# A change to a kernel

A Trainium2 kernel in Tile. Each change is traced through the code before it is run; then its result is given, and at the end why.

## The inputs

From the reference program:

~~~python
D_MODEL = 1024
BATCH = 1
SEQ = 512
DEPTH = 2
N_A_LAYERS = DEPTH // 2
N_B_LAYERS = DEPTH - N_A_LAYERS
N_DENSE_FFN = (DEPTH + 1) // 2
N_MOE_FFN = DEPTH // 2
S5_GROUP = 16
S5_GROUPS = D_MODEL // S5_GROUP
S5_STATE = 64
S5_DT_MIN = 1e-3
S5_DT_MAX = 1e-1
MLA_HEADS = 8
QK_NOPE = 128
QK_ROPE = 64
V_DIM = 128
Q_LORA = 256
KV_LORA = 128
ROPE_THETA = 10000.0
Q_BLOCK = 128
FFN_DIM = 2816
N_EXPERTS = 8
TOP_K = 2
EXPERT_DIM = 3584
ROUTE_BLOCK = 128
ALPHA = (2.0 * DEPTH) ** 0.25
BETA = (8.0 * DEPTH) ** -0.25
LN_EPS = 1e-5
RMS_EPS = 1e-6
kernel_name = 'yoco_s5_mla_moe_deepnorm'
~~~

The reference program's inputs, by name, type and shape:

~~~text
x: float32 [1, 512, 1024]
s5_lam_re: float32 [1, 64, 64]
s5_lam_im: float32 [1, 64, 64]
s5_log_step: float32 [1, 64]
s5_b_re: float32 [1, 64, 64, 16]
s5_b_im: float32 [1, 64, 64, 16]
s5_c_re: float32 [1, 64, 16, 64]
s5_c_im: float32 [1, 64, 16, 64]
s5_d: float32 [1, 1024]
s5_w_glu: float32 [1, 1024, 2048]
mla_q_w_a: float32 [1, 1024, 256]
mla_q_norm: float32 [1, 256]
mla_q_w_b: float32 [1, 256, 1536]
mla_o_w: float32 [1, 1024, 1024]
kv_w_a: float32 [1024, 192]
kv_norm: float32 [128]
kv_w_b: float32 [128, 2048]
ffn_w_in: float32 [1, 1024, 5632]
ffn_w_out: float32 [1, 2816, 1024]
moe_router: float32 [1, 1024, 8]
moe_w_in: float32 [1, 8, 1024, 7168]
moe_w_out: float32 [1, 8, 3584, 1024]
ln_g: float32 [2, 2, 1024]
ln_b: float32 [2, 2, 1024]
~~~

## The kernel

This version passes the check below. Parts that the changes do not touch are left out, as marked.

~~~python
import math
from contextlib import ExitStack
import concourse.bass as bass
import concourse.tile as tile
from concourse import mybir
F = mybir.dt.float32
R = mybir.dt.float32r
H = mybir.dt.float16
I32 = mybir.dt.int32
AF = mybir.ActivationFunctionType
OP = mybir.AluOpType
AX = mybir.AxisListType
D = 1024
KD = 8
SEQ = 512
TT = 4
G, NP, GC = 64, 64, 16
L = 8
NJ = SEQ // L
FFN = 2816
NF = FFN // 128
HEADS = 8
NE = 8
ED = 3584
CH = 256
NCH = ED // CH
CAPS = (168, 152, 144, 136, 132, 128, 124, 120)
PLAN = ((4,), (0, 7), (1, 6), (3,), (2, 5))
DUE = ((0, 7), (1, 6), (3, 2), (5,), ())
RANKS = [r for ph in PLAN for r in ph]
LAST = RANKS[-1]
TAIL = 10
WAIT = 4
LNE = 608
STEPS = [s.split() for s in "S0,m0 S1,Q0 m1,Q1,S2,m2 r0,e0 Q2,S3,m3 e1,Q3,,r2 n2 n3".split(",")]
MOE = [rc for ph in PLAN for rc in sorted(((r, c) for c in range(NCH) for r in ph),
       key=lambda rc: ((rc[1] + 0.5) * (1 - TAIL / NCH if ph == PLAN[-1] and rc[0] != LAST else 1), -rc[1]))]
ALPHA = math.sqrt(2.0)
NEG = -1.0e30
WS = 1024.0
XS = 16.0
HS = 16.0
GS = 16384.0
LNS = 608
RSQRT = 519526879.0
class Halves:
    def __init__(self, a, b):
        self.t = [a, b]
    def __getitem__(self, key):
        k = key[1]
        if isinstance(k, slice):
            return self.t[k.start // 4][(key[0], slice(k.start % 4, k.start % 4 + k.stop - k.start)) + key[2:]]
        return self.t[k // 4][(key[0], k % 4) + key[2:]]
class Stream:
    def __init__(self, k, chunks):
        self.k, self.chunks = k, chunks
        self.raw, self.out = {}, {}
        self.loaded = self.split = 0
    def load(self, upto, alloc=None):
        while self.loaded < min(upto, len(self.chunks)):
            i = self.loaded
            dst = alloc() if alloc else self.k.big.tile([128, 2048], F, name="raw", tag="r8", bufs=6)
            for ap, lo, hi, view in self.chunks[i]:
                d = dst[:, lo:hi]
                self.k.nc.sync.dma_start(view(d) if view else d, ap)
            self.raw[i] = dst
            self.loaded += 1
    def convert(self, upto, alloc=None, eng=None, scale=None):
        nc = self.k.nc
        eng = eng or nc.vector
        while self.split < min(upto, len(self.chunks)):
            i = self.split
            self.load(i + 1)
            n = max(c[2] for c in self.chunks[i])
            raw = self.raw.pop(i)[:, :n]
            if alloc:
                hi, lo = (t[:, :n] for t in alloc())
            else:
                w = self.k.wp.tile([128, 2, 2048], R, name="wf", tag="wf", bufs=2)
                hi, lo = w[:, 0, :n], w[:, 1, :n]
            parts = len(scale) if scale else 1
            for j in range(parts):
                c = slice(j * n // parts, (j + 1) * n // parts)
                if scale:
                    nc.scalar.activation(hi[:, c], raw[:, c], AF.Copy, scale=scale[j])
                    nc.vector.scalar_tensor_tensor(lo[:, c], raw[:, c], scale[j], hi[:, c].bitcast(F), op0=OP.mult,
                                                   op1=OP.subtract)
                else:
                    nc.scalar.activation(hi[:, c], raw[:, c], AF.Copy)
                    eng.tensor_sub(lo[:, c], raw[:, c], hi[:, c].bitcast(F))
            self.out[i] = (hi, lo)
            self.split += 1
    def get(self, i, ahead=True):
        self.convert(i + (2 if ahead else 1))
        self.load(i + (4 if ahead else 3))
        return self.out.pop(i)
class Kernel:
    def __init__(self, tc, A, out, dev=None):
        self.tc, self.nc, self.A, self.out = tc, tc.nc, A, out
        self.dev = dev or {}
        self.pools = []
    def pool(self, name, side, **kw):
        p = self.tc.alloc_tile_pool(name=name, bufs=1, side=side, **kw)
        self.pools.append(p)
        return p
    def close(self):
        for p in reversed(self.pools):
            if not p._released:
                p.release()
    def dump(self, name, ap):
        if name in self.dev.get("dump", {}):
            self.nc.sync.dma_start(self.dev["dump"][name], ap)
    def consts(self):
        nc = self.nc
        p = self.cp = self.pool("consts", "left")
        jp = p.tile([128, 128], I32, name="jp")
        nc.gpsimd.iota(jp, pattern=[[1, 128]], base=0, channel_multiplier=-1)
        self.ident = p.tile([128, 128], F, name="ident")
        nc.vector.tensor_scalar(self.ident, jp, 0.0, None, op0=OP.is_equal)
        self.identr = p.tile([128, 128], R, name="identr")
        nc.vector.tensor_scalar(self.identr, jp, 0.0, None, op0=OP.is_equal)
        self.identh = p.tile([128, 128], H, name="identh")
        nc.vector.tensor_scalar(self.identh, jp, 0.0, None, op0=OP.is_equal)
        self.maskr = p.tile([128, 128], R, name="maskr")
        nc.vector.tensor_scalar(self.maskr, jp, 0.0, NEG, op0=OP.is_gt, op1=OP.mult)
        self.before = p.tile([128, 128], H, name="before")
        nc.vector.tensor_scalar(self.before, jp, 0.0, None, op0=OP.is_gt)
        self.ones = p.tile([128, 128], H, name="ones")
        nc.vector.memset(self.ones, 1.0)
        self.sm = self.pool("small", "left")
    def small(self, shape, name, dtype=F, bufs=4):
        return self.sm.tile(shape, dtype, name=name, tag=name, bufs=bufs)
    def rsqrt(self, vs, mul, add):
        V = self.nc.vector
# ... lines 135 to 140 left out
        for _ in range(3):
            if n == 1:
                for v, h, y, t in w:
                    V.scalar_tensor_tensor(t, y, y, h, op0=OP.mult, op1=OP.mult)
            else:
                for v, h, y, t in w:
                    V.tensor_mul(t, y, y)
# ... lines 148 to 152 left out
    def load_gb(self, layer, which, eng=None):
        g = self.gbp.tile([128, 2, D], F, name="gb", tag="gb", bufs=1)
        for i, n in enumerate(("ln_g", "ln_b")):
            src = self.A[n][layer, which]
            (eng or self.nc.gpsimd).dma_start(g[:, i], bass.AP(tensor=src.tensor, offset=src.offset, ap=[[0, 128], [1, D]]))
        self.gb = g
        self.junk = self.gbp.tile([128, D], mybir.dt.bfloat16, name="junk", tag="junk", bufs=1)
    def ln(self, x, sums):
        m = self.ln_sq(x, sums)
        yield
        self.ln_norm([m])
        yield
        self.ln_gb(x)
        yield
    def ln_sq(self, x, sums):
        nc = self.nc
        V = nc.vector
        nm = self.small([128, 1], "ln_nm")
        if sums.shape[1] == 2:
            V.tensor_scalar(nm, sums[:, 0:1], sums[:, 1:2], -1.0 / D, op0=OP.add, op1=OP.mult)
        else:
            V.tensor_reduce(nm, sums, axis=AX.X, op=OP.add)
            V.tensor_scalar(nm, nm, -1.0 / D, None, op0=OP.mult)
        ss = self.small([128, 1], "ln_ss")
        nc.scalar.activation(self.junk, x, AF.Square, bias=nm, accum_out=ss)
        return x, nm, ss
    def ln_norm(self, ms):
        nc = self.nc
        rs = self.rsqrt([ss for _, _, ss in ms], 1.0 / D, 1e-5)
        nbs = [self.small([128, 1], "ln_nb") for _ in ms]
        for (x, nm, ss), r, nb in zip(ms, rs, nbs):
            nc.vector.tensor_mul(nb, nm, r)
        for (x, nm, ss), r, nb in zip(ms, rs, nbs):
            nc.scalar.activation(x, x, AF.Identity, scale=r, bias=nb)
    def ln_gb(self, x, cut=LNS):
        nc = self.nc
        g, b = self.gb[:x.shape[0], 0], self.gb[:x.shape[0], 1]
        for eng, c in ((nc.vector, slice(0, cut)), (nc.gpsimd, slice(cut, D)))[cut == 0:]:
            eng.tensor_mul(x[:, c], x[:, c], g[:, c])
            eng.tensor_add(x[:, c], x[:, c], b[:, c])
    def bank(self, name="ps"):
        return self.ps.tile([128, 512], F, name=name, tag="ps", bufs=8)
    def transpose_tt(self, src, tt):
        nc = self.nc
        for hf in range(2):
            p = self.bank()
            for i in range(4):
                k = hf * 4 + i
                nc.tensor.transpose(p[:, i * 128:(i + 1) * 128], src[:, k * 128:(k + 1) * 128], self.ident)
            pv = p.rearrange("p (k t) -> p k t", k=4)
            hi = self.xh[:, hf * 4:hf * 4 + 4, tt * 128:(tt + 1) * 128]
            nc.scalar.activation(hi, pv, AF.Copy)
            nc.vector.tensor_sub(self.xl[:, hf * 4:hf * 4 + 4, tt * 128:(tt + 1) * 128], pv, hi.bitcast(F))
    def warm(self, n):
        p = self.bank("warm").rearrange("p (a b) -> p a b", a=4)
        for _ in range(n):
            self.nc.tensor.matmul(p, self.identr, self.identr[:, None].to_broadcast([128, 4, 128]), start=True, stop=True)
    def mm3(self, out, lh, ll, rh, rl, first, last, **kw):
        mm = self.nc.tensor.matmul
        mm(out, lh, rh, start=first, stop=False, **kw)
        mm(out, lh, rl, start=False, stop=False, **kw)
        mm(out, ll, rh, start=False, stop=last, **kw)
    def glu_chunks(self):
        w = self.A["s5_w_glu"][0].rearrange("(k g r c) (v n) -> k r g c v n", k=4, r=2, c=GC, v=2)
        return [[(w[kp, r, :, :, v, q * 256:(q + 1) * 256], o + v * 256, o + (v + 1) * 256, None)
                 for kp in (k2, k2 + 1) for r in range(2) for v in range(2) for o in ((kp - k2) * 1024 + r * 512,)]
                for q in range(4) for k2 in (0, 2)]
    def glu_mms(self, acc, tt, kp, w):
        ts = slice(tt * 128, (tt + 1) * 128)
        for j in range(2):
            k = 2 * kp + j
            o = k % 4 * 512
            self.mm3(acc, self.xh[:, k, ts], self.xl[:, k, ts], w[0][:, o:o + 512], w[1][:, o:o + 512], k == 0, k == KD - 1)
    def glu_quarter(self, q, st, before=None):
        acc = [self.bank("glu") for _ in range(TT)]
        for kp in range(4):
            if kp % 2 == 0:
                w = st.get(2 * q + kp // 2, not before)
            if before:
                before(kp)
            for tt in range(TT):
                self.glu_mms(acc[tt], tt, kp, w)
                if kp == 3:
                    self.glu_evac(q, tt, acc[tt])
# ... lines 237 to 261 left out
    def glu_evac(self, q, tt, acc):
        nc = self.nc
        sg = self.tp.tile([128, 256], F, name="glu_s", tag="glu_s", bufs=2)
        nc.scalar.activation(sg, acc[:, 256:], AF.Sigmoid)
        nc.vector.tensor_mul(sg, acc[:, :256], sg)
        x = self.X[:, tt, q * 256:(q + 1) * 256]
        nc.vector.scalar_tensor_tensor(x, x, ALPHA, sg, op0=OP.mult, op1=OP.add, accum_out=self.lsum[:, tt, q:q + 1])
    def ffn_chunks(self):
        w = self.A["ffn_w_in"][0].rearrange("(k p) (v f) -> p k v f", p=128, v=2)
        c = []
        for f in range(NF):
            c.append([(w[:, :, v, f * 128:(f + 1) * 128], v * 1024, (v + 1) * 1024,
                       lambda d: d.rearrange("p (k f) -> p k f", k=KD)) for v in range(2)])
        w = self.A["ffn_w_out"][0].rearrange("(f p) d -> p f d", p=128)
        for f in range(0, NF, 2):
            c.append([(w[:, f:f + 2], 0, 2048, lambda d: d.rearrange("p (f d) -> p f d", f=2))])
        return c
    def ffn_in(self, st, first):
        for f in range(2):
            self.ffn_f(f, first[f], 0, 256)
            self.transpose_tt(self.X[:, 2 + f], 2 + f)
            st.convert(self.c_ffn + 3 + f)
        for f in range(2):
            self.ffn_f(f, first[f], 256, 512)
        first.clear()
        for f in range(2, NF):
            self.ffn_f(f, st.get(self.c_ffn + f), 0, 512)
    def ffn_f(self, f, w, t0, t1):
# ... lines 290 to 297 left out
        sg = self.tp.tile([128, 512], F, name="ffn_s", tag="ffn_s", bufs=2)[:, :n]
# ... lines 299 to 306 left out
    def slot(self, name, dtype=R, low=False):
        shape = [128, 4096 if dtype == H else 2048]
        if low:
            return self.sl.tile(shape, dtype, name=name, tag="s8", bufs=2)
        return self.sp.tile(shape, dtype, name=name, tag="s8", bufs=9)
    def pair(self):
        return self.slot("wh"), self.slot("wl")
# ... lines 314 to 327 left out
    def out_mms(self, acc, a, tt, w, first, last):
        ts = slice(tt * 128, (tt + 1) * 128)
        for k in range(2):
            for hf in range(2):
                s = slice(k * D + hf * 512, k * D + (hf + 1) * 512)
                self.mm3(acc[hf], a[0][:, k, ts], a[1][:, k, ts], w[0][:, s], w[1][:, s], first and k == 0, last and k == 1)
    def residual(self, tt, acc):
        sums = self.small([128, 2], "res_s")
        for hf in range(2):
            x = self.X[:, tt, hf * 512:(hf + 1) * 512]
            self.nc.vector.scalar_tensor_tensor(x, x, ALPHA, acc[hf], op0=OP.mult, op1=OP.add,
                                                accum_out=sums[:, hf:hf + 1])
        return self.ln(self.X[:, tt], sums)
    def mla_chunks(self):
        c = []
        wk = self.A["kv_w_a"].rearrange("(k p) n -> p k n", p=128)
        wq = self.A["mla_q_w_a"][0].rearrange("(k p) n -> p k n", p=128)
# ... lines 345 to 359 left out
    def mla_setup(self):
        nc = self.nc
        mp = self.mp = self.pool("mla", "left")
        self.cs = mp.tile([128, TT, 3, 32], F, name="cs")
        nc.sync.dma_start(self.cs, self.A["rope"].rearrange("(t p) v n -> p t v n", p=128))
        self.gq = mp.tile([128, 3], F, name="gq")
# ... lines 366 to 371 left out
        self.ch, self.cl = view(self.slot("ch")), view(self.slot("cl"))
        self.qa = [view(self.slot("qa")) for _ in range(2)]
        self.nt = self.slot("nt", F)
        self.rq = [self.slot("rq", F, low=True) for _ in range(2)]
    def mla_a(self, tt, wa):
# ... lines 377 to 379 left out
        for k in range(KD):
            for c0, c1, n, base in ((0, 192, 192, 0), (192, 448, 256, 768)):
                wh, wl = wa[k // 4]
                o = base + (k % 4) * n
                self.mm3(p[:, c0:c1], self.xh[:, k, ts], self.xl[:, k, ts], wh[:, o:o + n], wl[:, o:o + n],
                         k == 0 and c0 == 0, k == KD - 1, skip_group_check=True)
        b = tt % 2
        n4 = self.nt[:, b * 512:(b + 1) * 512]
# ... lines 388 to 390 left out
        nc.scalar.activation(self.junk[:, :256], p[:, 192:448], AF.Square, scale=1.0 / 16.0, accum_out=ss[:, 1:2])
        nc.scalar.activation(kr[:, 0], p[:, 128:192].rearrange("p (v n) -> p v n", v=2), AF.Copy)
        rs, = self.rsqrt([ss], 1.0, 1e-6)
        nc.vector.tensor_scalar(n4[:, 0:256], p[:, 192:448], rs[:, 1:2], None, op0=OP.mult)
        nc.vector.tensor_scalar(n4[:, 256:384], p[:, 0:128], rs[:, 0:1], None, op0=OP.mult)
        k2 = kr[:, 0]
        P = nc.gpsimd
        cos = self.cs[:, tt, 0, None, :].to_broadcast([128, 2, 32])
        sw = bass.AP(tensor=k2.tensor, offset=k2.offset + 32, ap=[k2.ap[0], [-32, 2], [1, 32]])
        P.tensor_mul(kr[:, 1], k2, cos)
# ... lines 401 to 405 left out
    def mla_a2(self, tt, n4):
        nc = self.nc
        ts = slice(tt * 128, (tt + 1) * 128)
        p = self.bank()
        for i in range(4):
            nc.tensor.transpose(p[:, i * 128:(i + 1) * 128], n4[:, i * 128:(i + 1) * 128], self.ident)
        pv = p.rearrange("p (k t) -> p k t", k=4)
        nc.scalar.activation(self.ch[:, :, ts], pv, AF.Copy)
        nc.vector.tensor_sub(self.cl[:, :, ts], pv, self.ch[:, :, ts].bitcast(F))
    def mla_rope_q(self, tt, w):
        nc = self.nc
# ... lines 417 to 419 left out
        for k in range(2):
            self.mm3(p, self.ch[:, k, ts], self.cl[:, k, ts], wh[:, k * 512:(k + 1) * 512],
                     wl[:, k * 512:(k + 1) * 512], k == 0, k == 1)
        r = self.rq[tt % 2]
        q4, t2 = (r[:, i * 512:(i + 1) * 512].rearrange("p (h v n) -> p h v n", h=HEADS, v=2) for i in range(2))
        qs = r[:, 1024:].rearrange("p (h v n) -> p h v n", h=HEADS, v=2)
        P = nc.gpsimd
        p4 = p.rearrange("p (h v n) -> p h v n", h=HEADS, v=2)
        cos = self.cs[:, tt, 0, None, :].to_broadcast([128, 2, 32])[:, None].to_broadcast([128, HEADS, 2, 32])
        sin = self.cs[:, tt, 1:3][:, None].to_broadcast([128, HEADS, 2, 32])
        sw = bass.AP(tensor=p4.tensor, offset=p4.offset + 32, ap=[p4.ap[0], [64, HEADS], [-32, 2], [1, 32]])
        nc.vector.tensor_mul(t2, sw, sin)
        nc.vector.tensor_mul(q4, p4, cos)
        P.tensor_add(q4, q4, t2)
        q3 = r[:, 0:512].rearrange("p (h n) -> p h n", h=HEADS)
        nc.scalar.activation(qs[:, :, 0].bitcast(R), q3, AF.Copy)
        P.tensor_sub(qs[:, :, 1], q3, qs[:, :, 0])
    def mla_rope_t(self, tt):
        nc = self.nc
        ts = slice(tt * 128, (tt + 1) * 128)
        for hf in range(2):
            pt = self.bank()
            for i in range(4):
                o = 1024 + (hf * 4 + i) * 128
                nc.tensor.transpose(pt[:, i * 128:(i + 1) * 128], self.rq[tt % 2][:, o:o + 128], self.ident)
            nc.scalar.activation(self.qa[hf][:, :, ts], pt.rearrange("p (h t) -> p h t", h=4), AF.Copy)
    def mla_v(self, hg, dst, w):
        nc = self.nc
        vh, vl = (d.rearrange("p (t n) -> p t n", t=TT) for d in dst)
        hs = slice(hg * 512, hg * 512 + 512)
        for tt in range(TT):
            ts = slice(tt * 128, (tt + 1) * 128)
            p = self.bank()
            self.mm3(p, self.ch[:, 2, ts], self.cl[:, 2, ts], w[0][:, hs], w[1][:, hs], True, True)
            nc.scalar.activation(vh[:, tt], p, AF.Copy)
            nc.vector.tensor_sub(vl[:, tt], p, vh[:, tt].bitcast(F))
        self.v[hg] = (vh, vl)
    def mla_qk(self, h, wq, wk):
        nc = self.nc
        out = self.slot("qk").rearrange("p (a t) -> p a t", a=4)
        p = [self.bank() for _ in range(2)]
        for k in range(2):
            s = slice(k * 1024 + h * 128, k * 1024 + (h + 1) * 128)
            self.mm3(p[0], wq[0][:, s], wq[1][:, s], self.ch[:, k], self.cl[:, k], k == 0, k == 1)
        s = slice(h * 128, h * 128 + 128)
        self.mm3(p[1], wk[0][:, s], wk[1][:, s], self.ch[:, 2], self.cl[:, 2], True, True)
        for i in range(2):
            nc.scalar.activation(out[:, 2 * i], p[i], AF.Copy)
            nc.vector.tensor_sub(out[:, 2 * i + 1], p[i], out[:, 2 * i].bitcast(F))
        return out
    def mla_scores(self, h, qb, qk):
        nc = self.nc
        n = (qb + 1) * 128
        qs = slice(qb * 128, n)
        p = self.bank()
        mm = nc.tensor.matmul
        qa = self.qa[h // 4][:, h % 4, qs]
        self.mm3(p[:, :n], qk[:, 0, qs], qk[:, 1, qs], qk[:, 2, :n], qk[:, 3, :n], True, False)
        mm(p[:, qs], self.identr, self.maskr, start=False, stop=False, skip_group_check=True)
        mm(p[:, :n], qa, self.ch[:, 3, :n], start=False, stop=False)
        mm(p[:, :n], qa, self.cl[:, 3, :n], start=False, stop=True)
        return p
    def mla_soft(self, qb, p):
        nc = self.nc
        n = (qb + 1) * 128
        nm = self.small([128, 1], "sm_m")
        nc.vector.tensor_reduce(nm, p[:, :n], axis=AX.X, op=OP.max, negate=True)
        yield True
        e = self.e[qb]
        s = self.small([128, 1], "sm_s")
        nc.scalar.activation(e, p[:, :n], AF.Exp, bias=nm, accum_out=s)
        yield True
        r = self.small([128, 1], "sm_r")
        nc.vector.reciprocal(r, s)
        if qb == 3:
            nc.scalar.activation(e, e, AF.Copy, scale=r)
        elif qb == 2:
            nc.vector.tensor_scalar(e, e, r, None, op0=OP.mult)
        else:
            nc.gpsimd.tensor_mul(e, e, r.to_broadcast([128, n]))
        yield False
    def mla_pt(self, qb):
        nc = self.nc
        p = self.bank()
        for kb in range(qb + 1):
            ks = slice(kb * 128, (kb + 1) * 128)
            nc.tensor.transpose(p[:, ks], self.e[qb][:, ks], self.ident)
        pv = p.rearrange("p (k t) -> p k t", k=4)[:, :qb + 1]
        ts = slice(qb * 128, (qb + 1) * 128)
        hi, lo = (t.rearrange("p (k t) -> p k t", k=4)[:, :qb + 1, ts] for t in self.pt)
        nc.scalar.activation(hi, pv, AF.Copy)
        return lambda: nc.vector.tensor_sub(lo, pv, hi.bitcast(F))
    def mla_pv(self, h):
        nc = self.nc
        vh, vl = self.v[h // 4]
        hs = slice((h % 4) * 128, (h % 4 + 1) * 128)
        ph, pl = (t.rearrange("p (k t) -> p k t", k=4) for t in self.pt)
        p = self.bank()
        mm = nc.tensor.matmul
        mm(p, vh[:, 0, hs], ph[:, 0], start=True, stop=False)
        for kb in range(1, 4):
            s = slice(kb * 128, 512)
            self.mm3(p[:, s], vh[:, kb, hs], vl[:, kb, hs], ph[:, kb, s], pl[:, kb, s], False, False,
                     skip_group_check=True)
        mm(p, vh[:, 0, hs], pl[:, 0], start=False, stop=False)
        mm(p, vl[:, 0, hs], ph[:, 0], start=False, stop=True)
        nc.scalar.activation(self.xh[:, h], p, AF.Copy)
        nc.vector.tensor_sub(self.xl[:, h], p, self.xh[:, h].bitcast(F))
    def mla(self, st):
        nc = self.nc
        c0 = self.c_mla
        X = self.X
        ln = []
        for tt, acc in enumerate(self.ffn_out(st)):
            ln.append(self.residual(tt, acc))
            next(ln[tt])
            if tt:
                next(ln[tt - 1])
            next(ln[tt])
            if tt in (0, 1):
                st.convert(c0 + 1 + tt, alloc=lambda: (self.slot("wah"), self.slot("wal")), eng=nc.gpsimd)
            if tt == 2:
                self.transpose_tt(X[:, 0], 0)
        self.tp.release()
        self.mla_setup()
        wa = [st.out.pop(c0 + i) for i in range(2)]
        self.transpose_tt(X[:, 1], 1)
        next(ln[3])
        self.load_gb(1, 0)
        n4 = {}
        def a(tt):
            n4[tt] = self.mla_a(tt, wa)
        def a2(tt):
            self.mla_a2(tt, n4.pop(tt))
        a(0)
        self.transpose_tt(X[:, 2], 2)
        a(1)
        st.convert(c0 + 3, scale=[self.gq[:, k:k + 1] for k in range(2)])
        wr = st.out.pop(c0 + 2)
        a2(0)
        self.transpose_tt(X[:, 3], 3)
# ... lines 561 to 565 left out
        self.dump("x2", X)
        st.convert(c0 + 4, scale=[self.gq[:, k:k + 1] for k in range(2)])
        wq = st.out.pop(c0 + 3)
        a2(2)
        self.mla_rope_q(1, wr)
        self.mla_rope_t(0)
        a2(3)
        self.nt = None
        st.load(c0 + 6)
        def halves(low):
            t = self.slot("wkv", low=low)
            return t[:, :1024], t[:, 1024:]
        skv = [self.gq[:, 2:3]]
        st.convert(c0 + 5, alloc=lambda: halves(False), scale=skv)
        st.convert(c0 + 6, alloc=lambda: halves(False), scale=skv)
        wk, wv = st.out.pop(c0 + 4), st.out.pop(c0 + 5)
        self.mla_rope_q(2, wr)
        self.mla_rope_t(1)
        self.mla_rope_q(3, wr)
        del wr
        qk = self.mla_qk(0, wq, wk)
        self.mla_rope_t(2)
        self.xh.t[1] = self.xl.t[1] = None
        self.v = {}
        self.mla_v(0, [self.big.tile([128, 2048], R, name="v0", tag="r8", bufs=6) for _ in range(2)], wv)
        self.mla_v(1, [self.slot("v1") for _ in range(2)], wv)
        del wv
        self.mla_rope_t(3)
        self.rq = None
        self.pt = [self.slot("pt", low=True) for _ in range(2)]
        ep = self.pool("softmax", "left")
        self.e = [ep.tile([128, (qb + 1) * 128], F, name=f"e{qb}") for qb in range(TT)]
        st.load(c0 + 8)
        soft = []
        for h in range(HEADS + 1):
            if h == HEADS:
                wq = wk = qk = self.qa = self.ch = self.cl = None
            for qb in range(TT):
                if h:
                    low = self.mla_pt(qb)
                soft = [m for m in soft if next(m)]
                if h:
                    low()
                if h < HEADS:
                    soft.append(self.mla_soft(qb, self.mla_scores(h, qb, qk)))
                    next(soft[-1])
            if h + 1 < HEADS:
                qk = self.mla_qk(h + 1, wq, wk)
            if h == 5:
                self.v[0] = None
                self.s5_xt(1)
            if h:
                self.mla_pv(h - 1)
            if h == 1:
                st.convert(c0 + 7)
                st.load(c0 + 9)
            if h == HEADS - 2:
                wq = wk = None
                st.convert(c0 + 8)
                st.load(c0 + 10)
            if h == HEADS - 1:
                st.convert(c0 + 9, alloc=lambda: (self.slot("wo"), self.slot("wo")))
        st.convert(c0 + 10, alloc=lambda: (self.slot("wo"), self.slot("wo")))
        self.v = self.pt = None
        ep.release()
        wo = [st.out.pop(c0 + 6 + i) for i in range(4)]
        self.route_setup()
        self.lg = None
        for tt in range(TT):
            if tt == 2:
                self.route_t(0)
            if tt == 3:
# ... lines 638 to 640 left out
            for c in range(4):
                self.out_mms(acc, (self.xh[:, 2 * c:2 * c + 2], self.xl[:, 2 * c:2 * c + 2]), tt, wo[c], c == 0, c == 3)
            ln = self.residual(tt, acc)
            next(ln)
            if tt == 3:
                self.route_t(2)
                self.route_l(1)
            list(ln)
            if tt < 3:
                self.route_x(tt)
        wo.clear()
        self.route_l(2)
        self.route_t(3)
# ... lines 654 to 656 left out
    def route_setup(self):
        nc = self.nc
        self.wr = self.mp.tile([128, KD, NE], F, name="wr")
        nc.sync.dma_start(self.wr, self.A["moe_router"][0].rearrange("(k p) e -> p k e", p=128))
        self.xfh, self.xfl = (self.slot(n, H, low=True).rearrange("p (t d) -> p t d", t=TT) for n in ("xfh", "xfl"))
        self.x3t = self.slot("x3t", F).rearrange("p (b k t) -> p b k t", b=2, k=KD)
    def route_t(self, tt):
        nc = self.nc
        x = self.X[:, tt]
        xt = self.x3t[:, tt % 2]
        for hf in range(2):
# ... lines 668 to 672 left out
            if hf:
                nc.scalar.activation(xt[:, 4:8], pv, AF.Copy)
            else:
                nc.vector.tensor_copy(xt[:, 0:4], pv)
    def route_l(self, tt):
        nc = self.nc
        if self.lg is None:
            self.lg = self.bank("lg")
        lg = self.lg
        xt = self.x3t[:, tt % 2]
        for k in range(KD):
            nc.tensor.matmul(lg[:, tt * NE:(tt + 1) * NE], xt[:, k], self.wr[:, k], start=k == 0, stop=k == KD - 1)
    def route_x(self, tt):
        nc = self.nc
        x = self.X[:, tt]
        nc.scalar.activation(self.xfh[:, tt], x, AF.Copy, scale=XS)
        nc.vector.scalar_tensor_tensor(self.xfl[:, tt], x, XS, self.xfh[:, tt], op0=OP.mult, op1=OP.subtract)
    def route(self, lg):
        nc = self.nc
        p = self.rp
        V = nc.vector
        bc = lambda a, s: a.to_broadcast(s)
        self.iof = p.tile([128, 256], F, name="iof")
        nc.gpsimd.iota(self.iof, pattern=[[1, 256]], base=0, channel_multiplier=0,
                       allow_small_or_imprecise_dtypes=True)
        self.capb = p.tile([128, NE], F, name="capb")
# ... lines 699 to 701 left out
        def t3(name):
            return p.tile(s3, F, name=name)
        def t2(name, n=TT):
            return p.tile([128, n], F, name=name)
        ev = self.iof[:, :NE]
        em = p.tile([128, NE], F, name="em")
# ... lines 708 to 712 left out
        M = p.tile(s3, H, name="M")
# ... lines 714 to 718 left out
        mc = p.tile([128, TT + 1, NE], H, name="mc")
# ... lines 720 to 732 left out
        gt = p.tile(s88, F, name="gt")
# ... lines 734 to 736 left out
        rh = p.tile(s88, F, name="rh")
        V.tensor_tensor(rh, bc(rk[:, None, :], s88), bc(ev[:, :, None], s88), op=OP.is_equal)
        tmp = p.tile(s88, F, name="tmp88")
# ... lines 740 to 742 left out
        self.order = p.tile([128, NE], I32, name="order")
# ... lines 744 to 746 left out
        self.pr = p.tile([128, TT, NE], F, name="pr")
        s4 = [128, TT, NE, NE]
        t4 = p.tile(s4, F, name="t4")
# ... lines 750 to 752 left out
        def keep():
            V.tensor_copy(cnt, pc[:, :NE])
        def late():
            tmp2 = p.tile(s88, F, name="tmp88b")
# ... lines 757 to 770 left out
            self.empty = p.tile([128, CAPS[LAST]], H, name="empty")
# ... lines 772 to 774 left out
            self.at = p.tile([128, 2 * NE], I32, name="at")
            self.gs = p.tile([128, 2 * NE], F, name="gs")
# ... lines 777 to 809 left out
            aux = self.aux = p.tile([128, TT, NE, 5], H, name="aux")
# ... lines 811 to 821 left out
            free = p.tile([128, 2], F, name="free")
# ... lines 823 to 828 left out
    def where(self, r):
        nc = self.nc
        V = nc.vector
        cap = CAPS[r]
        sel = self.hp.tile([128, TT, max(CAPS)], H, name="selw", tag="selw", bufs=1)
# ... lines 834 to 836 left out
        wt = self.hp.tile([128, 3], F, name="wt", tag="wt", bufs=2)
# ... lines 838 to 849 left out
        yield
    def one_hot(self, eng, r, tt, sel):
        cap = CAPS[r]
        eng.tensor_scalar(sel[:, tt, :cap], self.iof[:, 1:cap + 1], self.pr[:, tt, r:r + 1], None, op0=OP.is_equal)
        if r == LAST:
            self.nc.vector.scalar_tensor_tensor(sel[:, tt, :cap], self.empty, self.first[:, tt:tt + 1], sel[:, tt, :cap],
                                                op0=OP.mult, op1=OP.add)
    def dispatch(self, r, share=False):
        nc = self.nc
        cap = CAPS[r]
        sel = self.hp.tile([128, TT, max(CAPS)], H, name="sel", tag="sel", bufs=2)
# ... lines 861 to 863 left out
        t = self.xep.tile([128, 2 * KD * max(CAPS)], H, name="xe", tag="xe", bufs=4)[:, :2 * KD * cap]
# ... lines 865 to 882 left out
    def gbank(self):
        return self.pg.tile([128, 512], F, name="gu", tag="gu", bufs=3)
    def moe_load(self, upto):
        nc = self.nc
        wi = self.A["moe_w_in"][0].rearrange("e (k p) (v f) -> p e k v f", p=128, v=2)
        wo = self.A["moe_w_out"][0].rearrange("e (f p) d -> p e f d", p=128)
        while self.nload < min(upto, 3 * NE * NCH):
# ... lines 890 to 892 left out
            t = self.big.tile([128, 2048], F, name="mraw", tag="r8", bufs=6)
# ... lines 894 to 901 left out
    def moe_conv(self, i, part):
# ... lines 903 to 905 left out
        raw = self.mraw.pop((i, part))
        if part == 0:
            w = self.wp.tile([128, 2, 2, KD * CH], H, name="wi", tag="wf", bufs=2)
            w = [w[:, 0], w[:, 1]]
            w += [self.op.tile([128, 2 * D], H, name=n, tag=n, bufs=3) for n in ("woh", "wol")]
            self.mw[i] = w
        wih, wil, woh, wol = self.mw[i]
        hi, lo = (wih[:, part], wil[:, part]) if part < 2 else (woh, wol)
        nc.scalar.activation(hi, raw, AF.Copy, scale=WS)
        self.mlo.append((3 * i + part, lo, raw, hi))
    def moe_lo(self):
        if self.mlo:
            n, lo, raw, hi = self.mlo.pop(0)
            self.nc.vector.scalar_tensor_tensor(lo, raw, WS, hi, op0=OP.mult, op1=OP.subtract)
            self.moe_load(n + 7)
    def moe_in(self, i, ft):
# ... lines 922 to 932 left out
        sg = self.hp.tile([128, max(CAPS)], F, name="hs", tag="hs", bufs=3)[:, :cap]
        h = self.hp.tile([128, max(CAPS)], F, name="hf", tag="hf", bufs=3)[:, :cap]
        nc.scalar.activation(sg, p[:, :cap], AF.Silu, scale=1.0 / (WS * XS))
        nc.vector.scalar_tensor_tensor(h, p[:, cap:2 * cap], HS / (WS * XS), sg, op0=OP.mult, op1=OP.mult)
        hh = self.hp.tile([128, max(CAPS)], H, name="hh", tag="hh", bufs=5)[:, :cap]
        hl = self.hp.tile([128, max(CAPS)], H, name="hl", tag="hl", bufs=5)[:, :cap]
# ... lines 939 to 941 left out
    def moe_out(self, i):
# ... lines 943 to 946 left out
        if c == 0:
            n = 2 if direct else 3
            self.y[r] = self.py.tile([128, n, 512], F, name=f"y{n}", tag=f"y{n}", bufs=1)
# ... lines 950 to 963 left out
    def moe_add(self, r, s0, yr):
        n = min(128, CAPS[r] - s0)
        j = 2 * r + (s0 > 0)
        self.nc.gpsimd.indirect_dma_start(out=self.XD, out_offset=bass.IndirectOffsetOnAxis(ap=self.at[:n, j:j + 1], axis=0),
                                          in_=yr[:n], in_offset=None, compute_op=OP.add)
    def moe_y(self, r):
# ... lines 970 to 972 left out
        if cap <= 128:
            yr = self.hp.tile([128, D], F, name="yr", tag="yr", bufs=2)
# ... lines 975 to 979 left out
        ys = self.hp.tile([128, 3, 512], F, name="ys", tag="ys", bufs=1)
# ... lines 981 to 984 left out
    def moe_rows(self, r):
# ... lines 986 to 988 left out
        for s0 in range(0, cap, 128):
            n = min(128, cap - s0)
            yr = self.hp.tile([128, D], F, name="yr", tag="yr", bufs=2)
# ... lines 992 to 1001 left out
    def moe_sum(self):
        nc = self.nc
        V = nc.vector
# ... lines 1005 to 1009 left out
        v = self.va = self.xep.tile([128, KD * max(CAPS)], F, name="va", tag="xe", bufs=4)[:cap, :D]
# ... lines 1011 to 1013 left out
        sums, nm, ss, nb, sc = (self.hp.tile([128, TT], F, name="sum_" + n) for n in "abcde")
        self.sums = ss
        for _ in range(WAIT):
            yield
        def norm(tt, cut):
            if cut:
                nc.scalar.activation(acc[tt], acc[tt], AF.Identity, scale=sc[:, tt:tt + 1], bias=nb[:, tt:tt + 1])
            else:
                nc.gpsimd.tensor_scalar(acc[tt], acc[tt], sc[:, tt:tt + 1], nb[:, tt:tt + 1], op0=OP.mult, op1=OP.add)
        def end(tt, cut):
            self.ln_gb(acc[tt], cut)
            nc.sync.dma_start(self.out[0, tt * 128:(tt + 1) * 128], acc[tt])
        def first(tt):
            nc.scalar.activation(self.junk, acc[tt], AF.Identity, accum_out=sums[:, tt:tt + 1])
        def mean(tt):
            nc.gpsimd.tensor_scalar(nm[:, tt:tt + 1], sums[:, tt:tt + 1], -ALPHA / D, None, op0=OP.mult)
        def second(tt):
            nc.scalar.activation(self.junk, acc[tt], AF.Square, scale=ALPHA, bias=nm[:, tt:tt + 1],
                                 accum_out=ss[:, tt:tt + 1])
        def root(t0):
            c = slice(t0, t0 + 2)
            rs, = self.rsqrt([ss[:, c]], 1.0 / D, 1e-5)
            V.tensor_mul(nb[:, c], nm[:, c], rs)
            V.tensor_scalar(sc[:, c], rs, ALPHA, None, op0=OP.mult)
        def early(tt):
            norm(tt, 0)
            end(tt, 0)
# ... lines 1041 to 1069 left out
        at = [0] * len(PLAN)
# ... lines 1071 to 1119 left out
    def finish(self):
        nc = self.nc
        V = nc.vector
        p = self.hp
        cap = CAPS[LAST]
        bad = p.tile([128, TT + 2], H, name="bad")
# ... lines 1126 to 1140 left out
        def check(c, ss):
            n = ss.shape[0]
            ok = self.small([128, TT], "ok")[:n, :ss.shape[1]]
            V.tensor_scalar(ok, ss, 3.0e38, None, op0=OP.is_lt)
            V.tensor_scalar(bad[:n, c], ok, -1.0, 1.0, op0=OP.mult, op1=OP.add)
# ... lines 1146 to 1150 left out
        nb = p.tile([128, 1], F, name="nb")
        V.tensor_reduce(nb, ps[:, :TT + 2], axis=AX.X, op=OP.add)
        flag = self.rp.tile([128, 1], I32, name="flag")
        V.tensor_scalar(flag, nb, 0.0, None, op0=OP.is_gt)
        return flag
    def general(self, flag):
        nc, tc = self.nc, self.tc
        V = nc.vector
        reg = nc.values_load(flag[0:1, 0:1], min_val=0, max_val=1,
                             skip_runtime_bounds_check_because="the result of a comparison")
        with tc.If(reg > 0):
            p = self.pool("general", "right")
            ps = self.pool("general_ps", None, space=bass.MemoryType.PSUM)
            xt = p.tile([128, KD, 512], F, name="gxt")
            acc = p.tile([128, TT, D], F, name="gacc")
            for tt in range(TT):
                for k in range(KD):
                    b = ps.tile([128, 512], F, name="gp", tag="gp", bufs=6)
# ... lines 1169 to 1171 left out
            for e in range(NE):
                wi = self.A["moe_w_in"][0, e].rearrange("(k p) (v f) -> p k v f", p=128, v=2)
                wo = self.A["moe_w_out"][0, e].rearrange("(f p) d -> p f d", p=128)
                with tc.For_i(0, ED // 128, 1) as f:
                    w = p.tile([128, KD, 2, 128], F, name="gw", tag="gw", bufs=1)
                    for v in range(2):
                        nc.sync.dma_start(w[:, :, v], wi[:, :, v, bass.ds(f * 128, 128)])
                    w2 = p.tile([128, D], F, name="gw2", tag="gw2", bufs=1)
                    nc.sync.dma_start(w2, wo[:, bass.ds(f, 1)].rearrange("p o d -> p (o d)"))
                    b = [ps.tile([128, 512], F, name="gp", tag="gp", bufs=6) for _ in range(2)]
# ... lines 1182 to 1184 left out
                    h = p.tile([128, 512], F, name="gh", tag="gh", bufs=1)
                    nc.scalar.activation(h, b[0], AF.Silu)
                    V.tensor_mul(h, b[1], h)
                    for tt in range(TT):
                        for hf in range(2):
                            y = ps.tile([128, 512], F, name="gp", tag="gp", bufs=6)
# ... lines 1191 to 1201 left out
    def s5_loads(self):
        nc = self.nc
        A = self.A
        p = self.r2
        self.b = p.tile([128, 2, 32, GC], F, name="b")
        self.prm_in = p.tile([96, 128], F, name="prm_in")
        self.ls = p.tile([96, 2], F, name="ls")
# ... lines 1209 to 1212 left out
        self.d8 = p.tile([8, 128], F, name="s5_d8")
# ... lines 1214 to 1216 left out
        self.bz = self.big.tile([128, 2 * 16 * 64 + GC], F, name="s5_bz", tag="r8", bufs=6)
        nc.gpsimd.memset(self.bz, 0.0)
        self.cin = self.big.tile([128, 2048], F, name="cin", tag="r8", bufs=6).rearrange(
# ... lines 1220 to 1226 left out
        for q in range(2):
            t = self.wp.tile([128, 4096], F, name="xj", tag="wf", bufs=2)[:NJ].rearrange("j (t d) -> j t d", t=L)
# ... lines 1229 to 1231 left out
    def s5_tile(self, name, shape=(128, 32), dtype=F):
        return self.r2.tile(list(shape), dtype, name="s5_" + name)
    def s5_params(self):
        nc = self.nc
        V = nc.vector
        T = self.s5_tile
        MAGIC = 12582912.0
# ... lines 1239 to 1280 left out
        P = self.pw = self.r1.tile([128, 3, 4, 32], F, name="s5_pw")
# ... lines 1282 to 1310 left out
        self.bb = self.r3.tile([128, 2, 32, GC], F, name="s5_bb")
        self.cmul(V, self.bb, self.b, f, 0, 32)
    def s5_phases(self, mag):
        P = self.nc.gpsimd
        t = self.s5_tile("pt", (128, 2, 32))
        c = self.wp2 = self.s5_tile("wp", (128, 9, 4, 32))
# ... lines 1317 to 1337 left out
    def s5_decay(self):
        self.dec = self.big.tile([128, 32, NJ], F, name="dec", tag="r8", bufs=6)
        self.nc.scalar.activation(self.dec, self.m8[:, :, None].to_broadcast([128, 32, NJ]), AF.Copy)
        self.nc.vector.memset(self.dec[:, :, 0:1], 0.0)
    def s5_e(self, eng, h):
        E = self.big.tile([128, 2, 16, NJ], F, name="s5_E", tag="r8", bufs=6)
        eng.memset(E[:, 0, :, 0:1], 1.0)
        eng.memset(E[:, 1, :, 0:1], 0.0)
        for i in range(6):
            n = 1 << i
            self.cmul(eng, E[:, :, :, n:2 * n], E[:, :, :, 0:n], self.wp2[:, 3 + i, :, h * 16:h * 16 + 16], 0, 16)
        return E
    def cmul(self, eng, dst, x, cf, g0, g1, conj=False):
# ... lines 1351 to 1355 left out
        for g in range(g0, g1, step):
            s = slice(g, g + step)
            sh = [128, 2, step, n]
            t = self.r3.tile([128, 2, 512], F, name=nm, tag=nm, bufs=1)[:, :, :step * n]
# ... lines 1360 to 1365 left out
    def swap(x):
        return bass.AP(tensor=x.tensor, offset=x.offset + x.ap[1][0], ap=[x.ap[0], [-x.ap[1][0], 2]] + list(x.ap[2:]))
    def s5_u(self):
        nc = self.nc
        xg = self.big.tile([128, 2048], F, name="s5_xg", tag="r8", bufs=6)[:NJ]
        xg = xg.rearrange("j (v g t c) -> j v g t c", v=2, t=L, c=GC)
        def copy(b):
            nc.scalar.activation(xg[:, b % 2], self.xj[b // 4][:, :, b % 4 * 128:(b % 4 + 1) * 128].rearrange(
                "j t (g c) -> j g t c", c=GC), AF.Copy)
            if b % 4 == 3:
                self.xj[b // 4] = None
            return xg[:, b % 2]
# ... lines 1378 to 1386 left out
    def s5_a(self, eng, h):
        A = self.wp.tile([128, 2, 16, L * GC], F, name="s5_A", tag="wf", bufs=2)
        at = lambda t0, t1: A[:, :, :, t0 * GC:t1 * GC]
        hs = slice(h * 16, h * 16 + 16)
        pw = lambda i: self.pw[:, i, :, hs]
        self.cmul(eng, at(7, 8), self.bb[:, :, hs], pw(0), 0, 16)
        self.cmul(eng, at(6, 7), at(7, 8), pw(0), 0, 16)
        self.cmul(eng, at(4, 6), at(6, 8), pw(1), 0, 16)
        self.cmul(eng, at(0, 4), at(4, 8), pw(2), 0, 16)
        return A
    def s5_in(self, h, A, E):
        nc = self.nc
        V = nc.vector
        S = self.S
        V.memset(S[:, :, h * 16:h * 16 + 16, 0:1], 0.0)
        def trans(b, hh):
            p = self.bank()
            at = self.r3.tile([128, 2, 2, 128], F, name="s5_at", tag="s5_at", bufs=2)
            for i in range(2):
                for part in range(2):
                    o = (2 * i + part) * 128
                    nc.tensor.transpose(p[:, o:o + 128], A[:, part, b * 4 + hh * 2 + i], self.ident)
            nc.scalar.activation(at.rearrange("p i a s -> p (i a s)"), p, AF.Copy)
            return at
# ... lines 1411 to 1428 left out
    def turn(self, dst, x, E, back):
        V = self.nc.vector
        sh = list(x.shape)
        t = self.r3.tile([128, 2, 4 * NJ], F, name="s5_ctv", tag="s5_ctv", bufs=1)[:, :, :4 * NJ]
        t = t.rearrange("p a (g n) -> p a g n", g=4)[:, :, :, :sh[3]]
        V.tensor_mul(t, self.swap(x), E[:, 1, None].to_broadcast(sh))
        V.tensor_mul(dst, x, E[:, 0, None].to_broadcast(sh))
        for part in range(2):
            op = V.tensor_add if back == (part == 0) else V.tensor_sub
            op(dst[:, part], dst[:, part], t[:, part])
    def s5_scan(self, h, E):
        V = self.nc.vector
        hs = slice(h * 16, h * 16 + 16)
        dec = self.dec[:, hs].rearrange("p g j -> p (g j)")
        for part in range(2):
            s = self.S[:, part, hs].rearrange("p g j -> p (g j)")
            V.tensor_tensor_scan(s, dec, s, 0.0, op0=OP.mult, op1=OP.add)
        for b in range(4):
            s = self.S[:, :, h * 16 + b * 4:h * 16 + b * 4 + 4, 1:NJ]
            self.turn(s, s, E[:, :, b * 4:b * 4 + 4, 1:NJ], False)
    def s5_c(self):
        nc = self.nc
        for part in range(2):
            for hf in range(2):
# ... lines 1453 to 1457 left out
                for par in range(2):
                    rows = slice(par * 64, par * 64 + 64)
                    nc.scalar.activation(self.O[rows, part, hf * 16:hf * 16 + 16, 0:GC], pv[rows, :, par], AF.Copy,
                                         scale=-1.0 if part else 1.0)
    def s5_o(self, eng, h):
        hs = slice(h * 16, h * 16 + 16)
        ot = lambda l0, l1: self.O[:, :, hs, l0 * GC:l1 * GC]
        for i, n in enumerate((1, 2, 4)):
            self.cmul(eng, ot(n, 2 * n), ot(0, n), self.pw[:, i, :, hs], 0, 16, conj=True)
    def s5_dd(self):
        V = self.nc.vector
        p = self.r2
        eye = p.tile([128, 2 * GC], F, name="s5_eye")
        V.tensor_reduce(eye, self.ident.rearrange("p (q c) -> p c q", q=4), axis=AX.X, op=OP.add)
        dr = p.tile([8, 2, 4, 2, GC], F, name="s5_dr")
# ... lines 1473 to 1477 left out
        self.dd = self.r3.tile([128, 2, 8, 2 * GC], F, name="s5_dd")
# ... lines 1479 to 1481 left out
    def s5_bz(self, h):
        hs = slice(h * 16, h * 16 + 16)
        for par in range(2):
            rows = slice(par * 64, par * 64 + 64)
            self.nc.scalar.activation(self.bz[rows, GC:].rearrange("p (a g s c) -> p a g s c", a=2, s=4, c=GC)[:, :, :, 2 * par],
                                      self.bb[rows, :, hs], AF.Copy)
    def s5_t(self, h):
        self.T[h] = self.r1.tile([128, 32, 128], F, name="s5_T", tag="s5_T", bufs=1)
        return self.T[h]
    def s5_k(self, h):
        nc = self.nc
        mm = nc.tensor.matmul
        T = self.T[h]
        K = self.big.tile([128, 2, 4, 128], F, name="s5_K", tag="r8", bufs=6)
        for v in range(2):
            b = self.bank()
            for k in range(4):
# ... lines 1499 to 1501 left out
                O = [self.O[:, :, h * 16 + pr] for pr in prs]
# ... lines 1503 to 1519 left out
    def s5_y(self, dp):
        nc = self.nc
        mm = nc.tensor.matmul
        y = self.r1.tile([128, L, 2, 4, GC], F, name="s5_y", tag="s5_y", bufs=2)
        T = self.T[dp // 2]
# ... lines 1525 to 1541 left out
    def s5_xt(self, h):
        for x, n in ((self.xh, "xh"), (self.xl, "xl")):
            x.t[h] = self.big.tile([128, 4, 512], R, name=n, tag="r8", bufs=6)
    def s5_act(self, dp):
        nc = self.nc
        y = self.ydt.pop(dp)
        for t0 in (0, 4):
            p = self.bank()
            for t in range(4):
                nc.tensor.transpose(p[:, t * 128:(t + 1) * 128], y[:, t0 + t].rearrange("j i q c -> j (i q c)"), self.ident)
            pv = p.rearrange("p (t r j) -> p r t j", t=4, r=2)
            hi, lo = (x[:, 2 * dp:2 * dp + 2].rearrange("p r (j t) -> p r t j", t=L)[:, :, t0:t0 + 4]
                      for x in (self.xh, self.xl))
            nc.scalar.activation(hi, pv, AF.Copy)
            nc.vector.tensor_sub(lo, pv, hi.bitcast(F))
    def run(self):
# ... lines 1558 to 1561 left out
        self.XD = dram.tile([SEQ + 128, D], F, name="XD")
        psA = self.ps = self.pool("psA", None, space=bass.MemoryType.PSUM)
        self.wp = self.pool("w", "right")
        self.big = self.pool("big", "left")
        if phases != "moe":
            V = nc.vector
            self.r1 = self.pool("s5_1", "right")
            self.U = self.r1.tile([128, G, NJ], F, name="s5_U")
            self.S = self.r1.tile([128, 2, 32, NJ], F, name="s5_S")
            self.O = self.r1.tile([128, 2, 32, L * GC], F, name="s5_O")
# ... lines 1572 to 1580 left out
            E = [self.s5_e(nc.gpsimd, h) for h in range(2)]
# ... lines 1582 to 1615 left out
            E = self.dec = None
# ... lines 1617 to 1619 left out
            self.X = self.pool("x", "left").tile([128, TT, D], F, name="X")
# ... lines 1621 to 1624 left out
            def before(kp):
                if kp == 2:
                    self.s5_y(2)
                    self.s5_y(3)
                    self.s5_act(2)
                    self.s5_act(3)
                if kp == 3:
                    st.convert(3)
# ... lines 1633 to 1640 left out
            def ahead(kp):
                if kp == 2:
                    st.load(10, lambda: self.slot("raw", F))
                    st.convert(8, alloc=self.pair)
# ... lines 1645 to 1653 left out
        else:
            self.X = self.pool("x", "left").tile([128, TT, D], F, name="X")
# ... lines 1656 to 1680 left out
        self.py = self.pool("psY", None, space=bass.MemoryType.PSUM)
# ... lines 1682 to 1695 left out
def body(tc, A, out, dev=None):
    with tc.manual_schedule():
        Kernel(tc, A, out, dev).run()
_INS = ['x', 's5_lam_re', 's5_lam_im', 's5_log_step', 's5_b_re', 's5_b_im', 's5_c_re', 's5_c_im',
        's5_d', 's5_w_glu', 'mla_q_w_a', 'mla_q_norm', 'mla_q_w_b', 'mla_o_w', 'kv_w_a', 'kv_norm', 'kv_w_b',
        'ffn_w_in', 'ffn_w_out', 'moe_router', 'moe_w_in', 'moe_w_out', 'ln_g', 'ln_b']
_OUTS = [((1, 512, 1024), 'float32')]
def rope_table():
    import numpy as np
    inv = np.float32(10000.0) ** (-np.arange(0, 64, 2, dtype=np.float32) / np.float32(64))
    ang = np.arange(SEQ, dtype=np.float32)[:, None] * inv[None, :]
    return np.stack([np.cos(ang), -np.sin(ang), np.sin(ang)], axis=1).astype(np.float32)
def kernel(**inputs):
# ... lines 1709 to 1714 left out
    aps = {n: nc.dram_tensor(f"in_{n}_dram", a.shape, mybir.dt.from_np(a.dtype), kind="ExternalInput").ap()
           for n, a in arrays.items()}
    outs = [nc.dram_tensor(f"out_{i}_dram", s, mybir.dt.from_np(_np.dtype(d)), kind="ExternalOutput").ap()
# ... lines 1718 to 1723 left out
~~~

## The check

Each version is built for the chip and then run in the instruction-level simulator with its race detector on. The run must end, and the outputs must be finite and agree with the reference within bounds. A version can fail by a data race, a semaphore race, a deadlock, NaN or inf, wrong values, a read of memory that it has not written, or a refusal by the build. The simulator fills memory that was never written with NaN and refuses most reads of bytes that still belong to an earlier tile. Tile gives a tile its slot at its first write; tiles of one tag take their slots in the order in which the code first writes them, while other ready work may be reordered; a deadlock over slots is found when the kernel is built.

## Change 1, to the kernel above

~~~diff
--- before.py
+++ after.py
@@ -90,6 +90,15 @@
                     eng.tensor_sub(lo[:, c], raw[:, c], hi[:, c].bitcast(F))
             self.out[i] = (hi, lo)
             self.split += 1
+    def quarters(self, i, hi, lo, eng):
+        raw = self.raw.pop(i)
+        for j in range(4):
+            c = slice(j * 512, (j + 1) * 512)
+            self.k.nc.scalar.activation(hi[:, c], raw[:, c], AF.Copy)
+            eng.tensor_sub(lo[:, c], raw[:, c], hi[:, c].bitcast(F))
+            if j == 3:
+                self.out[i] = (hi, lo)
+            yield
     def get(self, i, ahead=True):
         self.convert(i + (2 if ahead else 1))
         self.load(i + (4 if ahead else 3))
@@ -597,9 +606,25 @@
         self.e = [ep.tile([128, (qb + 1) * 128], F, name=f"e{qb}") for qb in range(TT)]
         st.load(c0 + 8)
         soft = []
+        conv = []
+        def wf():
+            w = self.wp.tile([128, 2, 2048], R, name="wf", tag="wf", bufs=2)
+            return w[:, 0], w[:, 1]
         for h in range(HEADS + 1):
             if h == HEADS:
                 wq = wk = qk = self.qa = self.ch = self.cl = None
+                conv.append(st.quarters(c0 + 9, self.slot("wo"), self.slot("wo"), nc.gpsimd))
+            if h == 1:
+                conv.append(st.quarters(c0 + 6, *wf(), nc.gpsimd))
+                st.load(c0 + 9)
+            if h == 5:
+                self.v[0] = None
+                self.s5_xt(1)
+                conv.append(st.quarters(c0 + 7, *[self.big.tile([128, 2048], R, name="wo", tag="r8", bufs=6)
+                                                  for _ in range(2)], nc.gpsimd))
+            if h == HEADS - 1:
+                wq = wk = None
+                conv.append(st.quarters(c0 + 8, *wf(), nc.gpsimd))
             for qb in range(TT):
                 if h:
                     low = self.mla_pt(qb)
@@ -609,23 +634,16 @@
                 if h < HEADS:
                     soft.append(self.mla_soft(qb, self.mla_scores(h, qb, qk)))
                     next(soft[-1])
+                if conv and next(conv[0], True):
+                    conv.pop(0)
             if h + 1 < HEADS:
                 qk = self.mla_qk(h + 1, wq, wk)
-            if h == 5:
-                self.v[0] = None
-                self.s5_xt(1)
             if h:
                 self.mla_pv(h - 1)
-            if h == 1:
-                st.convert(c0 + 7)
-                st.load(c0 + 9)
             if h == HEADS - 2:
-                wq = wk = None
-                st.convert(c0 + 8)
                 st.load(c0 + 10)
-            if h == HEADS - 1:
-                st.convert(c0 + 9, alloc=lambda: (self.slot("wo"), self.slot("wo")))
-        st.convert(c0 + 10, alloc=lambda: (self.slot("wo"), self.slot("wo")))
+        for g in conv:
+            list(g)
         self.v = self.pt = None
         ep.release()
         wo = [st.out.pop(c0 + 6 + i) for i in range(4)]
~~~

### Trace

1. The diff, hunk by hunk.
- Hunk 1 adds the generator `quarters(i, hi, lo, eng)`: it pops `self.raw[i]`, converts four 512-column pieces (ScalarE `hi`, `eng` for `lo`), sets `self.out[i]` at `j == 3`, and does not touch `self.split` or call `load`.
- Hunk 2 adds `conv`, `wf()` (tag `wf`, bufs 2), and queues chunks c0+6 (h=1, `wf`), c0+7 (h=5, two new `r8` tiles), c0+8 (h=7, `wf`), c0+9 (h=8, two `s8` slots). `self.v[0] = None` and `s5_xt(1)` move to the top of h=5. `st.load(c0 + 9)` moves to the top of h=1.
- Hunk 3 steps `conv[0]` once per `qb`, removes the four `st.convert` calls, keeps `st.load(c0 + 10)` at h=6, and drains `conv` after the loop.

2. Generator stepping. `next(conv[0], True)` returns None on a yield and True on exhaustion.
- h=1: qb 0..3 issue j=0..3 of c0+6. h=2, qb=0: exhausted, popped.
- h=5: j=0..3 of c0+7. Popped at h=6, qb=0.
- h=7: j=0..3 of c0+8, still in the list.
- h=8: c0+9 is appended. qb=0 pops c0+8; qb 1..3 issue j=0..2 of c0+9; `list(g)` issues j=3.
All four `st.out` entries exist before `wo = [st.out.pop(c0 + 6 + i) ...]`.

3. Is each raw loaded before its pop? The pop runs at the first `next`. `st.load(c0 + 8)` covers c0+6 and c0+7; `load(c0 + 9)` at h=1 covers c0+8; `load(c0 + 10)` at the end of h=6 covers c0+9, popped at h=8. Each key is present. `out_mms` reads `k * D + hf * 512` up to 2048, so the chunks are 2048 wide and the four quarters cover every loaded column. `mla_chunks` is partly left out. The stale `self.split` matters only to a later `convert`; none is printed after `mla`, and the MoE uses `moe_load`.

4. Does the moved `self.v[0] = None` break a reader? Order inside iteration 5: the old code ran `mla_qk`, then `self.v[0] = None`, then `mla_pv(h - 1)` = `mla_pv(4)`, which reads `self.v[4 // 4]` = `v[1]`. The last reader of `v[0]` is `mla_pv(3)` at the end of h=4, before the top of h=5. Closed by `vh, vl = self.v[h // 4]`. `mla_pv(4)` writes `self.xh[:, 4]` = `t[1]`, created at the top of h=5, in time.

5. `wq = wk = None` now falls at h=7. The last `mla_qk(7, wq, wk)` is at h=6 (`h + 1 < HEADS`); at h=7 the test 8 < 8 is false. No use of None.

6. Tag `wf`, two slots. `wr` (chunk c0+2) and `wq` (c0+3) are `wf` tiles. `wr` is last read in `mla_rope_q(3, wr)`. The c0+6 tile, first written at h=1, takes that slot. The c0+8 tile, first written at h=7 qb=0, needs the slot of `wq`, whose last read is `mla_qk(7, ...)` at h=6, earlier in program order. Both are then held until `out_mms`; two live, two slots.

7. Tag `r8`, six slots, live tiles by hand in first-write order.
- Before the loop: `xh.t[0]`, `xl.t[0]` (2). They are tiles made by `s5_xt`, rewritten by `mla_pv(0..3)` and read by `out_mms`. `t[1]` are dead after `mla_a`. Raw c0+4, c0+5 are dead after their converts. `v0` pair (4). Raw c0+6, c0+7 (6).
- Top of h=1: `st.load(c0 + 9)` asks for a seventh, raw c0+8, on the Sync queue. It needs raw c0+6 released, whose readers are the four quarters issued later in h=1. The old code issued this load after the convert.
Can that wait close a cycle? The readers of raw c0+6 are ScalarE copies and GpSimd subtractions. They need the DMA of c0+6, earlier on Sync, and the `wf` slot of step 6, already free. Nothing in h=1 waits on Sync work behind this load. The DMA stalls until j=3 is done and then proceeds: a write on another engine with no path back, and Tile places a tile at its first write. The allocation order in the tag (c0+8 after c0+7) is respected, and no other `r8` tile is first written before h=5.

8. `r8` at h=5. Live at the top: `xh.t[0]`, `xl.t[0]`, raw c0+7, raw c0+8 = 4; the `v0` pair is released after `mla_pv(3)`, leaving 2 free. First writes in code order: `wo` hi and lo of c0+7 at qb=0 (6 live). After j=3 at qb=3, raw c0+7 is released (5 live). Then `mla_pv(4)` writes `self.xh[:, 4]`: new `xh.t[1]` (6 live), and `nc.vector.tensor_sub(self.xl[:, h], ...)`: new `xl.t[1]` needs a seventh slot.

9. Which tile can release one? `xh.t[0]`, `xl.t[0]`, `xh.t[1]` and the `wo` pair are read by `out_mms` after the loop; `out_mms` with c=2 also reads `xl.t[1]`, but c=0 and c=1 for tt=3 come after c=2 for tt=0 on TensorE, so none frees first. Raw c0+8 is read by the quarters at h=7. These need the `wq` slot, freed by `mla_qk(7)` at h=6, and sit on ScalarE behind h=5 and h=6 work.

10. Does h=6 depend on the blocked VectorE subtraction? In program order on VectorE it precedes h=6's `low()` and `tensor_reduce`; `body` runs under `tc.manual_schedule()`. With the order kept, VectorE stops at the `xl.t[1]` write. ScalarE's `Exp` at h=6 needs `nm` from VectorE's `tensor_reduce`, and with the written order kept on ScalarE too, the h=7 copies out of raw c0+8 stay behind that `Exp`. The cycle: `xl.t[1]` write, release of raw c0+8, ScalarE h=7, ScalarE h=6 `Exp`, VectorE h=6 reduce, `xl.t[1]` write.

11. Could reordering escape? The blocked subtraction holds one of 8 PSUM banks. If other ready work passed it, h=6 and h=7 would run on 7 banks; `mla_pv(5)` would write `xl[:, 5]`, also blocked, holding a second bank; `mla_qk(7)` precedes it, so `wq` frees and the h=7 quarters could run. An escape therefore exists only if the VectorE write is bypassed; the `manual_schedule` code is not printed. Raw c0+9, loaded at h=6, is an eighth request, ordered after `xl.t[1]`: once raw c0+8 frees one slot and `xl.t[1]` takes it, the six live tiles are `xh.t[0]`, `xl.t[0]`, `xh.t[1]`, `xl.t[1]` and the `wo` pair. All six are read by `out_mms` for tt=3, which on TensorE follows tt=0, c=3, which reads `wo[3]`, converted from raw c0+9. Releasing any slot needs all its readers, tt=3 included. The tt accumulators end in c=3, and the written order puts c=3 of tt=0 ahead. Raw c0+9 gets no slot until those reads end, and they need it. A second cycle stands behind the first.

12. Count against the old code: there the final live set was four x tiles plus at most two raws, exactly 6; the `wo` pair in `r8` fills the two raw slots.

13. Remaining places. Operands of the GpSimd `tensor_sub` are all SBUF, and `convert` already has `eng=nc.gpsimd` with the same dtypes at `wah`/`wal`; no PSUM operand. Tag `s8` loses one `wo` pair, so demand drops. No pool grows, since tile sizes match their tags.

14. Weighing. Values, names and loads are consistent. The `r8` tag is oversubscribed at `mla_pv(4)` (seven tiles for six slots) and again at `st.load(c0 + 10)`. The slot cycle should be found at build time, before any run, so the forecast is a deadlock over `r8` slots.

Verdict before the run: it deadlocks (chance of passing: 6 in 100).

### Result

The version deadlocked.

~~~text
DeadlockException: Deadlock detected!
Tile xl_5396 (needed by I-5515, InstTensorTensor from kernel.py::536) is waiting for a slot of tag 'r8' of pool 'big' (bufs=6); all of that tag's slots are held by raw_4949, wo_5397, wo_5398, xh_5395, xh_962, xl_963.
If the tiles on a line above must be live at the same time, raise bufs= for their tag or give some of them another tag.
  line 1737, in kernel: with tile.TileContext(nc) as tc:
~~~

## Trying a fix

Steps 8, 9 and 14 found this. `xl_5396` is the seventh request in `r8` (bufs=6); `wo_5397` and `wo_5398` are chunk c0+7's pair, and `raw_4949` is likely raw c0+8. The repair tried here keeps converted weights out of `r8` while retaining quarter steps.

~~~diff
--- before.py
+++ after.py
@@ -614,5 +614,6 @@
             if h == HEADS:
                 wq = wk = qk = self.qa = self.ch = self.cl = None
-                conv.append(st.quarters(c0 + 9, self.slot("wo"), self.slot("wo"), nc.gpsimd))
+                for i in (8, 9):
+                    conv.append(st.quarters(c0 + i, self.slot("wo"), self.slot("wo"), nc.gpsimd))
             if h == 1:
                 conv.append(st.quarters(c0 + 6, *wf(), nc.gpsimd))
@@ -621,9 +622,7 @@
                 self.v[0] = None
                 self.s5_xt(1)
-                conv.append(st.quarters(c0 + 7, *[self.big.tile([128, 2048], R, name="wo", tag="r8", bufs=6)
-                                                  for _ in range(2)], nc.gpsimd))
             if h == HEADS - 1:
                 wq = wk = None
-                conv.append(st.quarters(c0 + 8, *wf(), nc.gpsimd))
+                conv.append(st.quarters(c0 + 7, *wf(), nc.gpsimd))
             for qb in range(TT):
                 if h:
~~~

From h=5, `r8` holds four x tiles and raws c0+7 and c0+8: six. Raw c0+9 waits for the h=7 quarters of c0+7, whose `wf` slot `mla_qk(7)` frees. At h=8, `s8` needs two `v1` and four `wo` tiles, below nine. The later conversions drain mostly after the loop, before `out_mms`. The remaining risk is release timing of a raw held by its generator, though raw c0+8 evidently passed the same kind of wait. Chance of passing: 87 in 100.

The patched version passed the check.

The run confirms that removing the `wo` pair from `r8` cures the deadlock; the patched version was not run on a chip. It keeps quarter steps, but gives up converting c0+7 at h=5: c0+7 moves to h=7 and c0+8 to h=8, with five of the last eight quarters issued after the loop. The feared release timing did no harm.

## Why change 1 failed

The rule that decides the case is that a tile takes its slot at its first write and keeps it until its last access, read or write, so a write that finds its tag full is safe only if all accesses of some holder can finish without it. The first write comes from the check's description of Tile, and the message lists the six holders. Before the change no `wo` tile used `r8`: from `h == 5` the tag carried four x tiles and at most two raws, exactly its `bufs`.

On a chip. The build stops while the instructions are being ordered, so no program exists and nothing reaches a chip.

The trace in hindsight. Step 8 decided it, with step 9. The result settles step 11's doubt: no reordering freed a slot for the blocked subtraction, so the build stopped at the request of the first cycle. Step 7's early `st.load(c0 + 9)` stays in the patched version, which passed, so that wait closes no cycle. Step 11's second cycle was not reached; the patched version keeps `st.load(c0 + 10)` at the end of h=6 and lacks that cycle, having no `wo` tile in `r8`. Step 3 rested on the left-out parts of `mla_chunks` and `run`, step 7 on left-out lines for earlier `r8` tiles, and step 10 on a guess about `tc.manual_schedule()`.

To carry over. When a change adds tiles to a tag with fixed `bufs` or moves an allocation across loop trips, list the live tiles of that tag at every first write and compare with `bufs`. Where the count goes over, check whether any holder's last reader can run without the blocked write.
